# A change to a kernel

A Trainium2 kernel in raw Bass. Each change is traced through the code before it is run; then its result is given, and at the end why.

## The inputs

From the reference program:

~~~python
D_MODEL = 2048
BATCH = 1
SEQ = 512
DEPTH = 2
N_A_LAYERS = DEPTH // 2
N_B_LAYERS = DEPTH - N_A_LAYERS
EPS = 1e-6
ROPE_THETA = 500000.0
Q_BLOCK = 128
NEG = -1e30
MLA_HEADS = 16
MLA_Q_LORA = 512
MLA_KV_LORA = 512
MLA_NOPE = 128
MLA_ROPE = 64
MLA_QK = MLA_NOPE + MLA_ROPE
MLA_V = 128
MLA_WIDTH = MLA_HEADS * MLA_V
MLA_IN = MLA_Q_LORA + MLA_KV_LORA + MLA_ROPE + MLA_WIDTH
SWA_HEADS = 32
SWA_KV_HEADS = 8
SWA_GROUP = SWA_HEADS // SWA_KV_HEADS
SWA_HEAD_DIM = 64
SWA_ROPE = SWA_HEAD_DIM // 4
SWA_WINDOW = 128
SWA_WIDTH = SWA_HEADS * SWA_HEAD_DIM
SWA_KV_WIDTH = SWA_KV_HEADS * SWA_HEAD_DIM
SWA_IN = 2 * SWA_WIDTH
kernel_name = 'yoco_mla_swa_sink_hybrid'
_drawn_inputs = setup_inputs
def setup_inputs(seed: int = 0) -> dict:
    key = jax.random.key(seed)
    ks = jax.random.split(key, 24)
    f32 = jnp.float32
    def w(k, shape, fan_in):
        return jax.random.normal(k, shape, f32) * (fan_in ** -0.5)
    def gain(k, shape):
        return 1.0 + 0.02 * jax.random.normal(k, shape, f32)
    nA, nB = N_A_LAYERS, N_B_LAYERS
    x = jax.random.normal(ks[0], (BATCH, SEQ, D_MODEL), f32)
    offsets = jax.random.randint(ks[1], (BATCH, 1), 0, 4096, dtype=jnp.int32)
    positions = offsets + jnp.arange(SEQ, dtype=jnp.int32)[None, :]
    return {
        'x': x,
        'positions': positions,
        'a_norm': gain(ks[2], (nA, D_MODEL)),
        'a_w_in': w(ks[3], (nA, D_MODEL, MLA_IN), D_MODEL),
        'a_q_latent_norm': gain(ks[4], (nA, MLA_Q_LORA)),
        'a_w_q_up': w(ks[5], (nA, MLA_Q_LORA, MLA_HEADS * MLA_QK), MLA_Q_LORA),
        'a_kv_latent_norm': gain(ks[6], (nA, MLA_KV_LORA)),
        'a_w_kv_up': w(ks[7], (nA, MLA_KV_LORA, MLA_HEADS * (MLA_NOPE + MLA_V)), MLA_KV_LORA),
        'a_q_head_norm': gain(ks[8], (nA, MLA_QK)),
        'a_k_head_norm': gain(ks[9], (nA, MLA_QK)),
        'a_w_o': w(ks[10], (nA, MLA_WIDTH, D_MODEL), MLA_WIDTH),
        'kv_norm': gain(ks[11], (D_MODEL,)),
        'kv_w': w(ks[12], (D_MODEL, 2 * SWA_KV_WIDTH), D_MODEL),
        'kv_k_head_norm': gain(ks[13], (SWA_HEAD_DIM,)),
        'b_norm': gain(ks[14], (nB, D_MODEL)),
        'b_w_in': w(ks[15], (nB, D_MODEL, SWA_IN), D_MODEL),
        'b_q_head_norm': gain(ks[16], (nB, SWA_HEAD_DIM)),
        'b_sinks': 0.5 * jax.random.normal(ks[17], (nB, SWA_HEADS), f32),
        'b_w_o': w(ks[18], (nB, SWA_WIDTH, D_MODEL), SWA_WIDTH),
    }
def setup_inputs(seed=0):
    import zlib
    import numpy as np
    out = dict(_drawn_inputs(seed))
    spreads = {}
    factors = {'a_norm': 8.0,
     'a_q_latent_norm': 8.0,
     'a_kv_latent_norm': 8.0,
     'a_q_head_norm': 8.0,
     'a_k_head_norm': 8.0,
     'kv_norm': 8.0,
     'kv_k_head_norm': 8.0,
     'b_norm': 8.0,
     'b_q_head_norm': 8.0,
     'b_sinks': 196.972}
    for name, (base, spread) in spreads.items():
        noise = np.random.default_rng([zlib.crc32(name.encode()), seed]).standard_normal(out[name].shape)
        drawn = base * np.exp(spread * noise) if base else spread * noise
        out[name] = __import__('jax').numpy.asarray(drawn.astype(out[name].dtype))
    for name, factor in factors.items():
        out[name] = (out[name] * factor).astype(out[name].dtype)
    return out
~~~

## The kernel

This version passes the check below. Parts that the changes do not touch are left out, as marked.

~~~python
from contextlib import ExitStack
import concourse.bass as bass
from concourse import mybir
import numpy as np
ALU = mybir.AluOpType
ACT = mybir.ActivationFunctionType
F32 = mybir.dt.float32
F32R = mybir.dt.float32r
BF16 = mybir.dt.bfloat16
I32 = mybir.dt.int32
AX_X = mybir.AxisListType.X
P = 128
S = 512
TT = S // P
D = 2048
KD = D // P
# ... lines 17 to 19 left out
TWO_PI = 2.0 * np.pi
A_HEADS = 16
LORA = 512
KL = LORA // P
NOPE = 128
ROPE = 64
QK = NOPE + ROPE
VD = 128
KVW = NOPE + VD
A_SCALE = QK ** -0.5
A_GATE0 = 2 * LORA + ROPE
B_HEADS = 32
B_KV = 8
B_GRP = B_HEADS // B_KV
HD = 64
# ... lines 35 to 63 left out
PT_OFF = [0, 512, 896, 1152]
PT_W = [S - P * t for t in range(TT)]
# ... lines 66 to 69 left out
def two_pi_parts():
    parts, rest = [], TWO_PI
    for _ in range(3):
# ... lines 73 to 86 left out
def trunk(nc, x, positions, a_norm, a_w_in, a_q_latent_norm, a_w_q_up, a_kv_latent_norm, a_w_kv_up,
          a_q_head_norm, a_k_head_norm, a_w_o, kv_norm, kv_w, kv_k_head_norm, b_norm, b_w_in,
          b_q_head_norm, b_sinks, b_w_o, og_a_dram, og_b_dram, out):
    with ExitStack() as ctx:
        base = (nc.sbuf_base + 31) // 32 * 32
        ctx.enter_context(nc.sbuf_tensor("arena", [P, ARENA // 4], F32))
        def place(offset, *buffers):
            made = []
            for name, shape, dt in buffers:
                width = int(np.prod(shape[1:])) * (2 if dt == BF16 else 4)
                made.append(nc.alloc_sbuf_tensor_at(name, shape, dt, offset=base + offset))
                offset += (width + 31) // 32 * 32
            assert offset <= ARENA - 64, (buffers[-1][0], offset)
            return *made, offset
        (x_hi, x_lo, w_hi, w_lo, raw, ident, ident_bf, mask, ones, gcol, g_qn, g_kn, g_bk, g_bq, sink,
         rope_cc, rope_ss, r_bc, rx, rx2, latm, lat, ssx, ms, ss8, m8, r8, nmx, den, esk, rden, sk4,
         em, exps, sq_acc, sqt, junk, free) = place(
            0, ("x_hi", [P, KD, S], F32R), ("x_lo", [P, KD, S], F32R), ("w_hi", [P, RING, BW], F32R),
            ("w_lo", [P, RING, BW], F32R), ("raw", [P, NRAW, UW], F32), ("ident", [P, P], F32),
            ("ident_bf", [P, P], BF16), ("mask", [P, 2 * P], BF16), ("ones", [P, P], F32),
            ("gcol", [P, 56], F32), ("g_qn", [P, QK], F32), ("g_kn", [P, QK], F32), ("g_bk", [P, HD], F32),
            ("g_bq", [P, HD], F32), ("sink", [P, 2, B_HEADS], F32), ("rope_cc", [P, TT, ROPE], F32),
            ("rope_ss", [P, TT, ROPE], F32), ("r_bc", [P, S], F32), ("rx", [P, TT], F32),
            ("rx2", [P, TT], F32), ("latm", [P, 8], F32), ("lat", [P, 8], F32), ("ssx", [P, TT], F32),
            ("ms", [P, 8], F32), ("ss8", [P, 32], F32), ("m8", [P, 32], F32), ("r8", [P, 32], F32),
            ("nmx", [P, 16], F32), ("den", [P, 16], F32), ("esk", [P, 16], F32), ("rden", [P, 16], F32),
# ... lines 113 to 144 stand in the diff
        ft_ps = [bank("ft_ps0"), bank("ft_ps1")]
        gate_ps, o_ps = bank("gate_ps"), bank("o_ps")
        s_ps = [bank("s_ps0"), bank("s_ps1")]
        t_ps = [bank("t_ps0"), bank("t_ps1")]
        pv_ps = [o_ps, gate_ps]
        def sem(name):
            return ctx.enter_context(nc.semaphore(name))
        ld = [sem(f"ld{n}") for n in range(NRAW)]
        ld_x = [sem(f"ld_x{t}") for t in range(TT)]
        s_small, s_small2, s_chain_p, s_chain_d = sem("s_small"), sem("s_small2"), sem("s_chain_p"), sem("s_chain_d")
        s_scaled, s_hi, s_lo, s_ft = sem("s_scaled"), sem("s_hi"), sem("s_lo"), sem("s_ft")
        s_const, s_rows, s_rows_t, s_gcol = sem("s_const"), sem("s_rows"), sem("s_rows_t"), sem("s_gcol")
        s_red, s_sin, s_tab = sem("s_red"), sem("s_sin"), sem("s_tab")
        s_xt, s_xhi, s_xlo, s_ssx, s_rx = sem("s_xt"), sem("s_xhi"), sem("s_xlo"), sem("s_ssx"), sem("s_rx")
        s_csq, s_chi, s_clo, s_cacc = sem("s_csq"), sem("s_chi"), sem("s_clo"), sem("s_cacc")
        s_krrow, s_krt, s_kr, s_krrot, s_em = sem("s_krrow"), sem("s_krt"), sem("s_kr"), sem("s_krrot"), sem("s_em")
        s_statp, s_latm, s_lat = sem("s_statp"), sem("s_latm"), sem("s_lat")
        s_diag, s_rbp, s_rbc = sem("s_diag"), sem("s_rbp"), sem("s_rbc")
        s_score, s_max, s_exp, s_rden, s_pn = sem("s_score"), sem("s_max"), sem("s_exp"), sem("s_rden"), sem("s_pn")
        s_up, s_upev, s_m8, s_r8, s_norm = sem("s_up"), sem("s_upev"), sem("s_m8"), sem("s_r8"), sem("s_norm")
        s_krope, s_qprod, s_qrope, s_vcur = sem("s_krope"), sem("s_qprod"), sem("s_qrope"), sem("s_vcur")
        s_pt, s_pt_a, s_pt_d = sem("s_pt"), sem("s_pt_a"), sem("s_pt_d")
        s_qk, s_qk_a, s_qk_d = sem("s_qk"), sem("s_qk_a"), sem("s_qk_d")
        s_pv, s_gate, s_tanh, s_silu, s_og, s_ogst = (sem("s_pv"), sem("s_gate"), sem("s_tanh"), sem("s_silu"),
                                                      sem("s_og"), sem("s_ogst"))
        s_res, s_x1, s_x1sq, s_x1hi, s_x1lo, s_acc = (sem("s_res"), sem("s_x1"), sem("s_x1sq"), sem("s_x1hi"),
                                                      sem("s_x1lo"), sem("s_acc"))
        s_r1 = sem("s_r1")
        s_ftt, s_ftr, s_fev = sem("s_ftt"), sem("s_ftr"), sem("s_fev")
        s_ksq, s_kred, s_km, s_kpow, s_kn, s_kprod, s_kro = (sem("s_ksq"), sem("s_kred"), sem("s_km"), sem("s_kpow"),
                                                             sem("s_kn"), sem("s_kprod"), sem("s_kro"))
# ... lines 176 to 182 stand in the diff
        s_ptb, s_ptb_a, s_ptb_d, s_pvb = sem("s_ptb"), sem("s_ptb_a"), sem("s_ptb_d"), sem("s_pvb")
        s_gb, s_tb, s_lb, s_ogb, s_ogbst = sem("s_gb"), sem("s_tb"), sem("s_lb"), sem("s_ogb"), sem("s_ogbst")
        s_yr, s_y, s_ytr, s_yev = sem("s_yr"), sem("s_y"), sem("s_ytr"), sem("s_yev")
        s_st = [sem("s_st0"), sem("s_st1")]
        def blk(t, w):
            return t.rearrange("p (r w) -> p r w", w=w)
# ... lines 189 to 194 left out
        def _(sp):
            def load(c, more, per, dst_w, src):
# ... lines 197 to 200 left out
                sp.dma_start(blk(raw[:, c % NRAW, 0:n], dst_w), src).then_inc(ld[c % NRAW], 16)
# ... lines 202 to 241 left out
            for n in range(10):
                w, col = (w_in_b, n - 4) if n in (4, 5) else (w_kv, n if n < 4 else n - 2)
# ... lines 244 to 246 left out
            def body_b(g, last):
                for r in range(2):
                    load_tile(2 * (B_B + 2 + r) + OGU - 8, g, 2, w_in_b, (2 * g - 2 + r) * P + B_GATE0)
                for r in range(2):
                    col = (2 * g + r) * P + B_GATE0 if last else (2 * g + 2 + r) * P
# ... lines 252 to 283 left out
        def _(pool):
# ... lines 285 to 289 left out
            def scale(c, more, per, col, w, skip=0):
# ... lines 291 to 331 left out
            for r in range(2):
                ins = nc.gpsimd.tensor_tensor(latm[:, 4 * r:4 * r + 4], latm[:, 4 * r:4 * r + 4], rx2[:, :], ALU.mult)
# ... lines 334 to 336 left out
            for r in range(2):
                ins = nc.gpsimd.tensor_tensor(lat[:, 4 * r:4 * r + 4], latm[:, 4 * r:4 * r + 4], rx[:, :], ALU.mult)
            ins.then_inc(s_lat, 1)
            def rope_a(src, dst, prod_sem, prod, out_sem):
# ... lines 341 to 346 left out
                nc.gpsimd.tensor_tensor(dst, a_p1[:, :, :], a_p2[:, :, :], ALU.add).then_inc(out_sem, 1)
            pool.wait_ge(s_kr, 1)
            pool.wait_ge(s_tab, 1)
            link(nc.gpsimd.tensor_tensor(kr_g[:, :, :], kr[:, :, :],
                                         g_kn[:, NOPE:QK].unsqueeze(1).to_broadcast([P, TT, ROPE]), ALU.mult))
            chain[0] += 1
            rope_a(kr_g[:, :, :], kr_rot[:, :, :], s_chain_p, chain[0], s_krrot)
            pool.wait_ge(s_krrot, 1)
            def norm_a(i):
# ... lines 356 to 362 stand in the diff
                rope_a(a_tok[:, :, NOPE:QK], a_tok[:, :, NOPE:QK], s_qprod, i + 1, s_qrope)
            def p_norm(h, t):
                pool.wait_ge(s_rden, 4 * h + t + 1)
                w = P * (t + 1)
                v = prob[:, P_OFF[t]:P_OFF[t] + w]
# ... lines 368 to 370 left out
            scale(2 * B_G0, 0, 1, 0, P)
            nc.gpsimd.tensor_copy(v_cur[:, :, :], a_tok[:, :, 2 * QK:2 * QK + VD]).then_inc(s_vcur, 1)
# ... lines 373 to 424 left out
            def norm_b(g, tiles):
# ... lines 426 to 428 left out
                for r in range(2):
                    ins = nc.gpsimd.tensor_copy(k_dup[:, :, r * HD:(r + 1) * HD], kvb[:, :, bass.ds(g * HD, HD)])
# ... lines 431 to 470 left out
        def _(act):
            def copy(dst, src):
                return nc.scalar.activation(dst, src, ACT.Copy)
# ... lines 474 to 508 left out
            nc.scalar.activation(rope_cc[:, :, 0:ROPE // 2], red_c[:, :, :], ACT.Sin).then_inc(s_sin, 1)
            def latent(l, j, r):
# ... lines 511 to 514 left out
                copy(c_hi[:, n, :], ft_ps[r][:, :]).then_inc(s_chi, 1)
            for l in range(2):
                for j in range(4):
# ... lines 518 to 521 left out
                    elif n == 9:
                        hi(2 * B_UP0, 0, 1, 1, KL * QK, 0, s_ft, ft_done(7))
                        hi(2 * B_UP0 + 1, 0, 1, 1, UW, 0, s_ft, ft_done(7))
            def up_out(i, t):
# ... lines 526 to 543 stand in the diff
                nc.scalar.activation(prob[:, P_OFF[t]:P_OFF[t] + w], s_ps[t % 2][:, 0:w], ACT.Exp,
                                     bias=nmx[:, t:t + 1], accum_out=den[:, t:t + 1]).then_inc(s_exp, 1)
            def pt_out(h):
                for kt in (0, 2):
                    act.wait_ge(s_pt, 4 * h + kt + 1)
                    copy(prob_t[:, PT_OFF[kt]:PT_OFF[kt] + PT_W[kt]], t_ps[0][:, 0:PT_W[kt]]).then_inc(s_pt_a, 1)
            def tanh_a(h):
                act.wait_ge(s_gate, h + 1)
                nc.scalar.activation(silu[:, :], gate[:, :], ACT.Tanh, scale=0.5).then_inc(s_tanh, 1)
            act.wait_ge(s_lat, 1)
            for t in range(TT):
# ... lines 555 to 562 stand in the diff
                up_out(i, 0)
                exps_a(h, 0)
# ... lines 565 to 571 left out
                up_out(i, 3)
                if not last:
# ... lines 574 to 582 stand in the diff
            h = A_HEADS - 1
            exps_a(h, 0)
            hi(2 * B_GL, 0, 1, 0, UW, 0, s_up, 4 * A_HEADS)
            exps_a(h, 1)
            hi(2 * B_GL + 1, 0, 1, 0, UW, 0, s_up, 4 * A_HEADS)
# ... lines 588 to 590 left out
            def hi_og(u0, j0, j1):
                for j in range(j0, j1):
                    c = og_unit(u0, j)
                    act.wait_ge(ld[c % NRAW], loads(c))
                    copy(og_hi[:, 2 * j:2 * j + 2, :], blk(raw[:, c % NRAW, :], S)).then_inc(s_hi, 1)
# ... lines 596 to 601 left out
            def x1_out(j, r):
# ... lines 603 to 605 left out
                copy(x_hi[:, j, :], sqt[:, r, :]).then_inc(s_x1hi, 1)
            act.wait_ge(s_acc, 1)
            for r in range(2):
                act.wait_ge(s_x1, r + 1)
                nc.scalar.activation((silu if r else gate)[:, :], sqt[:, r, :], ACT.Square).then_inc(s_x1sq, 1)
                copy(x_hi[:, r, :], sqt[:, r, :]).then_inc(s_x1hi, 1)
# ... lines 612 to 619 left out
            def ft_out(n, f, r, first=False):
                act.wait_ge(s_ft, ft_done(f))
                if not first:
                    act.wait_ge(s_ftr, n - 1)
# ... lines 624 to 633 stand in the diff
                    hi_tile(2 * (B_KQV + n + 2) + OGU, 0, 1, 1 - n % 2, UNSCALED, F_KQV + 3 + n)
                if n == 8:
                    kt_out(0)
                    qt_out(0)
            def exps_b(c, hh):
                act.wait_ge(s_nmb, c + 1)
                for n in range(TT):
                    if n == 0:
                        src, dst = s_ps[0][:, 0:P], probb[:, 0, P:2 * P]
                    else:
                        src = (s_ps[0][:, P:3 * P], s_ps[1][:, 0:2 * P], s_ps[1][:, 2 * P:4 * P])[n - 1]
# ... lines 645 to 647 left out
                nc.scalar.activation(esk[:, 4 * hh:4 * hh + 4], nmx[:, 4 * hh:4 * hh + 4], ACT.Exp,
                                     bias=sk4[:, 1, hh:hh + 1]).then_inc(s_expb, 1)
            def ptb_out(c):
                act.wait_ge(s_ptb, 2 * c + 1)
                copy(probb_t[:, 0:S], t_ps[0][:, :]).then_inc(s_ptb_a, 1)
            def tanh_b(n):
                act.wait_ge(s_gb, n + 1)
                nc.scalar.activation(silu[:, :], gate[:, :], ACT.Tanh, scale=0.5).then_inc(s_tb, 1)
# ... lines 656 to 711 left out
        def _(dve):
# ... lines 713 to 751 left out
            for t in range(TT):
                ins = nc.vector.tensor_scalar(angle[:, t, :], inv[:, :], pos[:, t:t + 1], None, ALU.mult)
            link(ins)
            for quarter, dst in ((0.0, red_s), (0.25, red_c)):
                link(nc.vector.tensor_scalar(turn[:, :, :], angle[:, :, :], 1.0 / TWO_PI, quarter, ALU.mult, ALU.add))
                link(nc.vector.tensor_scalar(turn[:, :, :], turn[:, :, :], MAGIC, MAGIC, ALU.add, ALU.subtract))
                src = angle
                for part in two_pi_parts():
                    link(nc.vector.scalar_tensor_tensor(out=red[:, :, :], in0=turn[:, :, :], scalar=-part,
                                                        in1=src[:, :, :], op0=ALU.mult, op1=ALU.add))
                    src = red
# ... lines 763 to 787 left out
            def spread(count):
                for t in range(TT):
                    ins = nc.vector.tensor_scalar(diag[:, t, :], ident[:, :], rx[:, t:t + 1], None, ALU.mult)
                ins.then_inc(s_diag, 1)
            dve.wait_ge(s_ft, ft_done(8))
            nc.vector.tensor_copy(kr_row[:, :], ft_ps[0][0:ROPE, :]).then_inc(s_krrow, 1)
            dve.wait_ge(s_statp, 1)
            nc.vector.tensor_copy(latm[:, :], t_ps[1][:, 0:8]).then_inc(s_latm, 1)
# ... lines 796 to 798 left out
            nc.vector.tensor_tensor(kr[:, :, :], blk(t_ps[0][:, 0:TT * ROPE], ROPE),
                                    rx[:, :].unsqueeze(2).to_broadcast([P, TT, ROPE]), ALU.mult).then_inc(s_kr, 1)
# ... lines 801 to 804 left out
            link(nc.vector.tensor_tensor(sq_kr, kr[:, :, :], kr[:, :, :], ALU.mult))
            link(nc.vector.tensor_reduce(em[:, 4:8], sq_kr, AX_X, ALU.add))
            nc.vector.tensor_scalar(em[:, 4:8], em[:, 4:8], 1.0 / QK, EPS, ALU.mult, ALU.add).then_inc(s_em, 1)
            def means_a(i):
                dve.wait_ge(s_upev, 4 * i + 4)
                nc.vector.scalar_tensor_tensor(out=m8[:, 0:8], in0=ss8[:, 0:8], scalar=1.0 / QK, in1=em[:, :],
                                               op0=ALU.mult, op1=ALU.add).then_inc(s_m8, 1)
            def norm_a(i):
                dve.wait_ge(s_r8, i + 1)
# ... lines 814 to 829 stand in the diff
                                        negate=True).then_inc(s_max, 1)
            def rden_a(h, t):
                dve.wait_ge(s_exp, 4 * h + t + 1)
                nc.vector.reciprocal(rden[:, t:t + 1], den[:, t:t + 1]).then_inc(s_rden, 1)
            def pt_out(h, kt):
                dve.wait_ge(s_pt, 4 * h + kt + 1)
                nc.vector.tensor_copy(prob_t[:, PT_OFF[kt]:PT_OFF[kt] + PT_W[kt]],
                                      t_ps[1][:, 0:PT_W[kt]]).then_inc(s_pt_d, 1)
# ... lines 838 to 851 left out
            means_a(0)
# ... lines 853 to 860 stand in the diff
                max_a(h, 1)
# ... lines 862 to 870 left out
                if not last:
                    lo(2 * B_UP1, i, 1, 0, KL * QK)
                    lo(2 * B_UP1 + 1, i, 1, 0, UW)
                pt_out(h, 1)
# ... lines 875 to 883 stand in the diff
            body_a(A_HEADS - 1, True)
            h = A_HEADS - 1
# ... lines 886 to 896 left out
            def lo_og(u0, j0, j1):
                for j in range(j0, j1):
                    c = og_unit(u0, j)
# ... lines 900 to 906 stand in the diff
            dve.wait_ge(s_score, 4 * A_HEADS)
# ... lines 908 to 942 left out
            nc.vector.tensor_copy(latm[:, 0:TT], t_ps[1][:, 0:TT]).then_inc(s_latm, 1)
# ... lines 944 to 949 left out
            def means_b(g):
# ... lines 951 to 954 left out
                nc.vector.tensor_scalar(m8[:, 0:16], ss8[:, 0:16], 1.0 / HD, EPS, ALU.mult, ALU.add).then_inc(s_qm, 1)
            def norm_b(g):
                v = q_tok[:, :, :].rearrange("p t (h d) -> p (t h) d", d=HD)
                dve.wait_ge(s_qpow, g + 1)
                nc.vector.tensor_tensor(v, v, r8[:, 0:16].unsqueeze(2).to_broadcast([P, 16, HD]),
                                        ALU.mult).then_inc(s_qs, 1)
# ... lines 961 to 973 stand in the diff
                if n == 1:
                    dve.wait_ge(s_rbp, 2)
                    nc.vector.tensor_copy(r_bc[:, :], gate_ps[:, :]).then_inc(s_rbc, 1)
                elif n == 4:
                    dve.wait_ge(s_ksq, 1)
                    nc.vector.tensor_reduce(ss8[:, :], ksq[:, :, :].rearrange("p t (h d) -> p (t h) d", d=HD), AX_X,
                                            ALU.add).then_inc(s_kred, 1)
                    dve.wait_ge(s_kred, 1)
                    nc.vector.tensor_scalar(m8[:, :], ss8[:, :], 1.0 / HD, EPS, ALU.mult, ALU.add).then_inc(s_km, 1)
                elif n == 5:
                    dve.wait_ge(s_kpow, 1)
                    for t in range(TT):
# ... lines 986 to 988 left out
                        ins = nc.vector.tensor_tensor(v, v, g_bk[:, :].unsqueeze(1).to_broadcast([P, B_KV, HD]), ALU.mult)
                    ins.then_inc(s_kn, 1)
# ... lines 991 to 1019 left out
            def sinks_b(g):
                for r in range(2):
                    ins = nc.vector.tensor_copy(sk4[:, r, :], sink[:, r, bass.ds(g * B_GRP, B_GRP)])
# ... lines 1023 to 1036 left out
            def body_b(g):
# ... lines 1038 to 1053 left out
                ft_tok(9 + 2 * g, 1, q_tok[:, :, P:2 * P])
# ... lines 1055 to 1057 left out
                means_b(g)
                max_b(c + 3, 3)
# ... lines 1060 to 1069 stand in the diff
                body_b(g)
            c0, n0 = 4 * B_KV - 4, 2 * B_KV - 2
# ... lines 1072 to 1082 left out
            dve.wait_ge(s_qt, 2 * B_KV)
            dve.wait_ge(s_kt, B_KV)
# ... lines 1085 to 1108 left out
        def _(pe):
            pe.sem_inc(s_ft, RING)
            def split_mm(dst, hi_a, lo_a, hi_b, lo_b, first, last):
                nc.tensor.matmul(dst, hi_a, hi_b, start=first, stop=False)
                nc.tensor.matmul(dst, hi_a, lo_b, start=False, stop=False)
                return nc.tensor.matmul(dst, lo_a, hi_b, start=False, stop=last)
            def tile(dst, slot, src_hi, src_lo, k0, k1):
                for k in range(k0, k1):
                    w = slice(k * P, (k + 1) * P)
                    mm = split_mm(dst[:, :], w_hi[:, slot, w], w_lo[:, slot, w], src_hi[:, k, :], src_lo[:, k, :],
# ... lines 1119 to 1130 left out
            for n in range(4 * TT):
# ... lines 1132 to 1136 left out
                for f in range(4):
                    mm = nc.tensor.transpose(banks[n % 4][:, f * P:(f + 1) * P],
# ... lines 1139 to 1150 left out
            def token_sums(n, count):
                for r in range(n):
                    for t in range(TT):
                        mm = nc.tensor.matmul(t_ps[1][:, 4 * r + t:4 * r + t + 1], sq_acc[:, r, t * P:(t + 1) * P],
                                              ones[:, 0:1], start=True, stop=True)
                mm.then_inc(s_statp, 1)
            def spread():
                for t in range(TT):
                    mm = nc.tensor.matmul(gate_ps[:, t * P:(t + 1) * P], ones[:, :], diag[:, t, :], start=True, stop=True)
# ... lines 1160 to 1164 left out
            for t in range(TT):
                mm = nc.tensor.transpose(t_ps[0][:, t * ROPE:(t + 1) * ROPE], kr_row[:, t * P:(t + 1) * P],
                                         ident[0:ROPE, 0:ROPE])
            mm.then_inc(s_krt, 1)
            pe.wait_ge(s_diag, 1)
            spread()
            def up(i, t, slot):
# ... lines 1172 to 1174 left out
                tok = slice(t * P, (t + 1) * P)
                for k in range(KL):
                    w = slice(k * QK, (k + 1) * QK)
                    split_mm(dst[:, 0:QK], c_hi[:, k, tok], c_lo[:, k, tok], w_hi[:, slot, w], w_lo[:, slot, w],
                             k == 0, k == KL - 1)
                for k in range(KL):
                    w = slice(UW + k * KVW, UW + (k + 1) * KVW)
                    mm = split_mm(dst[:, QK:QK + KVW], c_hi[:, KL + k, tok], c_lo[:, KL + k, tok], w_hi[:, slot, w],
# ... lines 1183 to 1198 stand in the diff
                for t in range(kt, TT):
                    mm = nc.tensor.transpose(t_ps[kt % 2][:, (t - kt) * P:(t - kt + 1) * P],
                                             prob[:, P_OFF[t] + kt * P:P_OFF[t] + (kt + 1) * P], ident[:, :])
                mm.then_inc(s_pt, 1)
            def pv(h, kt):
                mm = nc.tensor.matmul(o_ps[:, kt * P:S], v_cur[:, kt, :], prob_t[:, PT_OFF[kt]:PT_OFF[kt] + PT_W[kt]],
                                      start=kt == 0, stop=kt == TT - 1)
                if kt == TT - 1:
                    mm.then_inc(s_pv, 1)
# ... lines 1208 to 1213 left out
            pe.wait_ge(s_kr, 1)
            pe.wait_ge(s_norm, 1)
# ... lines 1216 to 1230 stand in the diff
            def gate_and_probs(h, c, more, slot):
                split_ready(c, more, 1)
# ... lines 1233 to 1246 left out
            def body_a(i, last):
# ... lines 1248 to 1254 left out
                pe.wait_ge(s_norm, i + 1)
                qk(i, 0)
# ... lines 1257 to 1270 stand in the diff
            h = A_HEADS - 1
            for t in range(TT):
                attend_a(h, t)
            gate_and_probs(h, 2 * B_GL, 0, 0)
            pe.wait_ge(s_vcur, A_HEADS)
            for kt in range(TT):
                pv(h, kt)
# ... lines 1278 to 1283 left out
            pe.wait_ge(s_upev, 4 * A_HEADS)
# ... lines 1285 to 1291 left out
            def transpose_tile(n, r):
                pe.wait_ge(s_ftt, n + 1)
                for t in range(TT):
                    mm = nc.tensor.transpose(t_ps[r][:, t * P:(t + 1) * P], ftt[:, r, t * P:(t + 1) * P], ident[:, :])
# ... lines 1296 to 1315 left out
            def kt(g):
                for t in range(TT):
                    mm = nc.tensor.transpose(t_ps[0][:, t * P:(t + 1) * P], k_dup[:, t, :], ident[:, :])
# ... lines 1319 to 1325 stand in the diff
                r = n % 2
                pe.wait_ge(s_ftt, n - 1)
# ... lines 1328 to 1335 left out
            tile(ft_ps[1], 0, x_hi, x_lo, 8, 11)
            pe.wait_ge(s_kdup, 1)
# ... lines 1338 to 1360 stand in the diff
                for kb in (0, 1) if r == 0 else (2, 3):
                    at = kb % 2 * 2 * P
                    mm = nc.tensor.transpose(t_ps[r][:, at:at + P], probb[:, kb, P:2 * P], ident[:, :])
                    if kb < TT - 1:
                        mm = nc.tensor.transpose(t_ps[r][:, at + P:at + 2 * P], probb[:, kb + 1, 0:P], ident[:, :])
                mm.then_inc(s_ptb, 1)
            def pvb(c, hh):
                part = slice(HD * (hh % 2), HD * (hh % 2) + HD)
                dst = pv_ps[hh // 2]
                pe.wait_ge(s_ptb_a, c + 1)
                pe.wait_ge(s_ptb_d, c + 1)
                for n in range(TT):
                    mm = nc.tensor.matmul(dst[part, n * P:(n + 1) * P], v_g[:, n, :],
                                          probb_t[:, 2 * n * P:(2 * n + 1) * P], start=True, stop=n == 0)
                    if n:
                        mm = nc.tensor.matmul(dst[part, n * P:(n + 1) * P], v_g[:, n - 1, :],
                                              probb_t[:, (2 * n - 1) * P:2 * n * P], start=False, stop=True)
# ... lines 1378 to 1385 stand in the diff
                    dst = ft_ps[j % 2]
                    score_b(c + j, j)
                    if j >= 2:
                        pe.wait_ge(s_ftt, 9 + 2 * g + j - 2)
# ... lines 1390 to 1394 left out
                    if j == 2:
                        pe.wait_ge(s_ptb_d, c + 2)
# ... lines 1397 to 1401 left out
                    tile(dst, slot, x_hi, x_lo, 6, 8)
# ... lines 1403 to 1410 stand in the diff
                    tile(dst, slot, x_hi, x_lo, 11, 13)
                    pe.wait_ge(s_pnb, c + j + 1)
                    if j == 1:
                        pe.wait_ge(s_fev, 9 + 2 * g)
# ... lines 1415 to 1422 stand in the diff
                    if j == 0:
                        pe.wait_ge(s_vg, g)
                    pvb(c + j, j)
# ... lines 1426 to 1433 stand in the diff
                if k0 < 8 < k1:
# ... lines 1435 to 1462 left out
            def y_transpose(n, r):
                pe.wait_ge(s_y, n + 1)
                for t in range(TT):
                    mm = nc.tensor.transpose(t_ps[r][:, t * P:(t + 1) * P], sqt[:, r, t * P:(t + 1) * P], ident[:, :])
# ... lines 1467 to 1497 left out
        args.append(nc.dram_tensor(n, (KD, P, S), _mybir.dt.float32, kind="Internal").ap())
# ... lines 1499 to 1502 left out
~~~

## The check

Each version is built for the chip and then run in the instruction-level simulator with its race detector on. The run must end, and the outputs must be finite and agree with the reference within bounds. A version can fail by a data race, a semaphore race, a deadlock, NaN or inf, wrong values, a read of memory that it has not written, or a refusal by the build. The simulator fills memory that was never written with NaN and refuses most reads of bytes that still belong to an earlier tile.

## Change 1, to the kernel above

~~~diff
--- before.py
+++ after.py
@@ -113,32 +113,33 @@
             ("sk4", [P, 2, B_GRP], F32), ("em", [P, 8], F32), ("exps", [P, 32], F32),
             ("sq_acc", [P, 2, S], F32), ("sqt", [P, 2, S], F32), ("junk", [P, S], F32))
         c_hi, c_lo, a0 = place(free, ("c_hi", [P, 2 * KL, S], F32R), ("c_lo", [P, 2 * KL, S], F32R))
-        a_tok, a_p1, a_p2, q_t, k_t, qr_t, kr_t, prob, prob_t, v_cur, a1 = place(
+        a_tok, a_p1, a_p2, q_hi, q_lo, k_hi, k_lo, qr_s, kr_h, kr_l, prob, prob_t, v_cur, a1 = place(
             a0, ("a_tok", [P, TT, 2 * QK + VD], F32), ("a_p1", [P, TT, ROPE], F32),
-            ("a_p2", [P, TT, ROPE], F32), ("q_t", [P, S], F32),
-            ("k_t", [P, S], F32), ("qr_t", [ROPE, S], F32), ("kr_t", [ROPE, S], F32),
+            ("a_p2", [P, TT, ROPE], F32), *((n, [P, S], F32R) for n in ("q_hi", "q_lo", "k_hi", "k_lo")),
+            ("qr_s", [P, S], F32R), ("kr_h", [P, S], F32R), ("kr_l", [P, S], F32R),
             ("prob", [P, 1280], F32), ("prob_t", [P, 1280], F32), ("v_cur", [P, TT, VD], F32))
+        K0 = QK + ROPE
         x_tok, x1 = place(a0, ("x_tok", [P, TT, D], F32))
-        tail = max(a1, x1)
+        live = free + 8 * KD * S * 3 // 4
+        tail = max(a1, x1, live + 41 * 512)
         gate, silu, og, a2 = place(tail, ("gate", [P, S], F32), ("silu", [P, S], F32), ("og", [P, S], F32))
-        kr_g, kr_rot, _ = place(a2, ("kr_g", [P, TT, ROPE], F32), ("kr_rot", [P, TT, ROPE], F32))
+        kr_rot, _ = place(a2, ("kr_rot", [P, TT, ROPE], F32))
         g_row, pos_row, pos_rowf, pos, inv, turn, red, fix, angle, red_s, red_c, _ = place(
             tail, ("g_row", [56, P], F32), ("pos_row", [TT, P], I32), ("pos_rowf", [TT, P], F32),
             ("pos", [P, TT], F32), ("inv", [P, ROPE // 2], F32),
             *((n, [P, TT, ROPE // 2], F32) for n in ("turn", "red", "fix", "angle", "red_s", "red_c")))
         diag, kr_row, _ = place(tail, ("diag", [P, TT, P], F32), ("kr_row", [ROPE, S], F32))
-        kr, _ = place(tail + 4 * 2 * S, ("kr", [P, TT, ROPE], F32))
+        kr, kr_g, _ = place(tail + 4 * 2 * S, ("kr", [P, TT, ROPE], F32), ("kr_g", [P, TT, ROPE], F32))
         og_hi, og_lo, og_end = place(free, ("og_hi", [P, KD, S], F32R), ("og_lo", [P, KD, S], F32R))
         assert og_end <= tail
         kvb, ftt, ksq, p1, p2, p3, p4, q_tok, k_dup, b0 = place(
             free, ("kvb", [P, TT, 2 * B_KV * HD], F32), ("ftt", [P, 2, S], F32), ("ksq", [P, TT, S], F32),
             *((f"p{n}", [P, TT, B_KV, BH], F32) for n in range(1, 5)), ("q_tok", [P, TT, B_GRP * HD], F32),
             ("k_dup", [P, TT, 2 * HD], F32))
-        live = free + 8 * KD * S - 14 * 1024 - 512
         assert b0 <= live
-        k_tg, q_t2, probb, probb_t, v_g, b1 = place(
-            live, ("k_tg", [P, S], F32), ("q_t2", [P, 2, S], F32), ("probb", [P, TT, 2 * P], F32),
-            ("probb_t", [P, 7 * P], F32), ("v_g", [P, TT, HD], F32))
+        k_h, k_l, q_st, probb, probb_t, v_g, b1 = place(
+            live, ("k_h", [P, S], F32R), ("k_l", [P, S], F32R), ("q_st", [P, B_GRP, S], F32R),
+            ("probb", [P, TT, 2 * P], F32), ("probb_t", [P, 7 * P], F32), ("v_g", [P, TT, HD], F32))
         assert b1 <= tail
         def bank(name):
             return ctx.enter_context(nc.psum_tensor(name, [P, S], F32))
@@ -176,7 +177,7 @@
         s_qsq, s_qred, s_qm, s_qpow, s_qs, s_qn = (sem("s_qsq"), sem("s_qred"), sem("s_qm"), sem("s_qpow"),
                                                    sem("s_qs"), sem("s_qn"))
         s_qp, s_qro, s_kdup, s_vg = sem("s_qp"), sem("s_qro"), sem("s_kdup"), sem("s_vg")
-        s_kt, s_kt_a, s_qt, s_qt_a, s_qt_d = sem("s_kt"), sem("s_kt_a"), sem("s_qt"), sem("s_qt_a"), sem("s_qt_d")
+        s_kt, s_kt_a, s_kt_d, s_qt, s_qt_a, s_qt_d = sem("s_kt"), sem("s_kt_a"), sem("s_kt_d"), sem("s_qt"), sem("s_qt_a"), sem("s_qt_d")
         s_sb, s_mxb, s_skb, s_nmb, s_expb, s_denb, s_rdb, s_pnb = (
             sem("s_sb"), sem("s_mxb"), sem("s_skb"), sem("s_nmb"), sem("s_expb"), sem("s_denb"), sem("s_rdb"),
             sem("s_pnb"))
@@ -356,7 +357,7 @@
                 pool.wait_ge(s_m8, i + 1)
                 nc.gpsimd.tensor_tensor(r8[:, 0:8], m8[:, 0:8], exps[:, 0:8], ALU.pow).then_inc(s_r8, 1)
                 pool.wait_ge(s_r8, i + 1)
-                nc.gpsimd.tensor_tensor(a_tok[:, :, NOPE + QK:2 * QK], kr_rot[:, :, :],
+                nc.gpsimd.tensor_tensor(a_tok[:, :, QK:K0], kr_rot[:, :, :],
                                         r8[:, 4:8].unsqueeze(2).to_broadcast([P, TT, ROPE]),
                                         ALU.mult).then_inc(s_krope, 1)
                 pool.wait_ge(s_norm, i + 1)
@@ -526,18 +527,20 @@
                 act.wait_ge(s_up, 4 * i + t + 1)
                 src = ft_ps[t % 2]
                 nc.scalar.activation(a_tok[:, t, 0:QK], src[:, 0:QK], ACT.Copy, scale=lat[:, t:t + 1])
-                kv = blk(a_tok[:, t, NOPE:NOPE + 2 * QK], QK)[:, :, ROPE:QK]
-                nc.scalar.activation(kv, blk(src[:, QK:QK + KVW], NOPE), ACT.Copy, scale=lat[:, 4 + t:5 + t])
+                nc.scalar.activation(a_tok[:, t, K0:K0 + KVW], src[:, QK:QK + KVW], ACT.Copy, scale=lat[:, 4 + t:5 + t])
                 nc.scalar.activation(sqt[:, t % 2, 0:QK], src[:, 0:QK], ACT.Square, scale=lat[:, t:t + 1],
                                      accum_out=ss8[:, t:t + 1])
                 nc.scalar.activation(sqt[:, t % 2, QK:QK + NOPE], src[:, QK:QK + NOPE], ACT.Square, scale=lat[:, 4 + t:5 + t],
                                      accum_out=ss8[:, 4 + t:5 + t]).then_inc(s_upev, 1)
-            def q_out(i):
-                act.wait_ge(s_qk, 4 * i + 1)
-                copy(q_t[:, :], t_ps[0][:, :]).then_inc(s_qk_a, 1)
-            def qr_out(i):
-                act.wait_ge(s_qk, 4 * i + 3)
-                copy(qr_t[:, :], t_ps[0][0:ROPE, :]).then_inc(s_qk_a, 1)
+            def qk_high(i):
+                act.wait_ge(s_qk, 3 * i + 1)
+                copy(q_hi[:, :], t_ps[0][:, :]).then_inc(s_qk_a, 1)
+                act.wait_ge(s_qk, 3 * i + 2)
+                copy(k_hi[:, :], t_ps[1][:, :]).then_inc(s_qk_a, 1)
+                act.wait_ge(s_qk, 3 * i + 3)
+                copy(qr_s[0:ROPE, :], s_ps[0][0:ROPE, :]).then_inc(s_qk_a, 1)
+                copy(kr_h[ROPE:P, :], s_ps[0][ROPE:P, :]).then_inc(s_qk_a, 1)
+                copy(kr_h[0:ROPE, :], s_ps[0][ROPE:P, :]).then_inc(s_qk_a, 1)
             def exps_a(h, t):
                 act.wait_ge(s_max, 4 * h + t + 1)
                 w = P * (t + 1)
@@ -555,8 +558,7 @@
                 up_out(0, t)
             hi(2 * B_UP1, 0, 1, 0, KL * QK, 0, s_ft, ft_done(8))
             hi(2 * B_UP1 + 1, 0, 1, 0, UW, 0, s_ft, ft_done(8))
-            q_out(0)
-            qr_out(0)
+            qk_high(0)
             def body_a(i, last):
                 h = i - 1
                 act.wait_ge(s_vcur, i)
@@ -574,9 +576,8 @@
                     hi(2 * B_UP1, i, 1, 0, KL * QK, 0, s_up, 4 * i + 4)
                     hi(2 * B_UP1 + 1, i, 1, 0, UW, 0, s_up, 4 * i + 4)
                 pt_out(h)
-                q_out(i)
+                qk_high(i)
                 tanh_a(h)
-                qr_out(i)
             with act.Fori(1, A_HEADS - 1) as i:
                 body_a(i, False)
             body_a(A_HEADS - 1, True)
@@ -624,10 +625,12 @@
                 copy(ftt[:, r, :], ft_ps[r][:, :]).then_inc(s_ftt, 1)
             def kt_out(g):
                 act.wait_ge(s_kt, g + 1)
-                copy(k_tg[:, :], t_ps[0][:, :]).then_inc(s_kt_a, 1)
+                copy(k_h[:, :], t_ps[0][:, :]).then_inc(s_kt_a, 1)
             def qt_out(g):
-                act.wait_ge(s_qt, 2 * g + 1)
-                copy(q_t2[:, 0, :], t_ps[0][:, :]).then_inc(s_qt_a, 1)
+                for r in range(2):
+                    act.wait_ge(s_qt, 2 * g + r + 1)
+                    copy(q_st[0:HD, 2 * r, :], s_ps[r][0:HD, :])
+                    copy(q_st[HD:P, 2 * r + 1, :], s_ps[r][HD:P, :]).then_inc(s_qt_a, 1)
             for n in range(10):
                 ft_out(n, F_KQV + n, n % 2, n < 2)
                 if n < 9:
@@ -814,16 +817,22 @@
                 for t in range(TT):
                     nc.vector.scalar_tensor_tensor(out=a_tok[:, t, 0:QK], in0=a_tok[:, t, 0:QK],
                                                    scalar=r8[:, t:t + 1], in1=g_qn[:, :], op0=ALU.mult, op1=ALU.mult)
-                    ins = nc.vector.scalar_tensor_tensor(out=a_tok[:, t, QK:QK + NOPE], in0=a_tok[:, t, QK:QK + NOPE],
+                    ins = nc.vector.scalar_tensor_tensor(out=a_tok[:, t, K0:K0 + NOPE], in0=a_tok[:, t, K0:K0 + NOPE],
                                                          scalar=r8[:, 4 + t:5 + t], in1=g_kn[:, 0:NOPE],
                                                          op0=ALU.mult, op1=ALU.mult)
                 ins.then_inc(s_norm, 1)
-            def k_out(i):
-                dve.wait_ge(s_qk, 4 * i + 2)
-                nc.vector.tensor_copy(k_t[:, :], t_ps[1][:, :]).then_inc(s_qk_d, 1)
-            def kr_out(i):
-                dve.wait_ge(s_qk, 4 * i + 4)
-                nc.vector.tensor_copy(kr_t[:, :], t_ps[1][0:ROPE, :]).then_inc(s_qk_d, 1)
+            def rest(dst, src, high):
+                return nc.vector.tensor_tensor(dst, src, high.bitcast(F32), ALU.subtract)
+            def qk_low(i):
+                dve.wait_ge(s_qk_a, 5 * i + 1)
+                rest(q_lo[:, :], t_ps[0][:, :], q_hi[:, :])
+                dve.wait_ge(s_qk_a, 5 * i + 2)
+                rest(k_lo[:, :], t_ps[1][:, :], k_hi[:, :])
+                dve.wait_ge(s_qk_a, 5 * i + 3)
+                rest(qr_s[ROPE:P, :], s_ps[0][0:ROPE, :], qr_s[0:ROPE, :])
+                dve.wait_ge(s_qk_a, 5 * i + 4)
+                rest(kr_l[ROPE:P, :], s_ps[0][ROPE:P, :], kr_h[ROPE:P, :])
+                rest(kr_l[0:ROPE, :], s_ps[0][ROPE:P, :], kr_h[ROPE:P, :]).then_inc(s_qk_d, 1)
             def max_a(h, t):
                 dve.wait_ge(s_score, 4 * h + t + 1)
                 nc.vector.tensor_reduce(nmx[:, t:t + 1], s_ps[t % 2][:, 0:P * (t + 1)], AX_X, ALU.max,
@@ -853,8 +862,7 @@
             norm_a(0)
             lo(2 * B_UP1, 0, 1, 0, KL * QK)
             lo(2 * B_UP1 + 1, 0, 1, 0, UW)
-            k_out(0)
-            kr_out(0)
+            qk_low(0)
             def body_a(i, last):
                 h = i - 1
                 max_a(h, 0)
@@ -875,9 +883,8 @@
                 norm_a(i)
                 pt_out(h, 3)
                 gate_a(h)
-                k_out(i)
+                qk_low(i)
                 silu_a(h)
-                kr_out(i)
                 og_a(h)
             with dve.Fori(1, A_HEADS - 1) as i:
                 body_a(i, False)
@@ -900,7 +907,7 @@
                     dve.wait_ge(s_hi, c + 1)
                     nc.vector.tensor_tensor(og_lo[:, 2 * j:2 * j + 2, :], blk(raw[:, c % NRAW, :], S),
                                             og_hi[:, 2 * j:2 * j + 2, :].bitcast(F32), ALU.subtract).then_inc(s_lo, 1)
-            dve.wait_ge(s_qk, 4 * A_HEADS)
+            dve.wait_ge(s_qk, 3 * A_HEADS)
             dve.wait_ge(s_vcur, A_HEADS)
             lo_og(U_OGA, 0, 2)
             pt_out(h, 1)
@@ -961,13 +968,19 @@
                 dve.wait_ge(s_qs, g + 1)
                 nc.vector.tensor_tensor(v, v, g_bq[:, :].unsqueeze(1).to_broadcast([P, 16, HD]),
                                         ALU.mult).then_inc(s_qn, 1)
-            def qt_out(g):
-                dve.wait_ge(s_qt, 2 * g + 2)
-                nc.vector.tensor_copy(q_t2[:, 1, :], t_ps[1][:, :]).then_inc(s_qt_d, 1)
+            def kt_out(g):
+                dve.wait_ge(s_kt_a, g + 1)
+                rest(k_l[:, :], t_ps[0][:, :], k_h[:, :]).then_inc(s_kt_d, 1)
+            def qt_out(g, r):
+                dve.wait_ge(s_qt_a, 2 * g + r + 1)
+                rest(q_st[HD:P, 2 * r, :], s_ps[r][0:HD, :], q_st[0:HD, 2 * r, :])
+                rest(q_st[0:HD, 2 * r + 1, :], s_ps[r][HD:P, :], q_st[HD:P, 2 * r + 1, :]).then_inc(s_qt_d, 1)
             for n in range(10):
                 dst, col = (q_tok, n - 4) if n in (4, 5) else (kvb, n if n < 4 else n - 2)
                 if n == 9:
-                    qt_out(0)
+                    kt_out(0)
+                    for r in range(2):
+                        qt_out(0, r)
                 ft_tok(n, n % 2, dst[:, :, col * P:(col + 1) * P])
                 if n < 9:
                     lo_tile(2 * (B_KQV + n + 2) + OGU, 0, 1, 1 - n % 2)
@@ -1060,10 +1073,12 @@
                 gate_b(2 * g - 2, f0 + 2, 0)
                 norm_b(g)
                 prob_b(c + 3, 3)
+                kt_out(g)
                 og_b(2 * g - 2, 0, 4 * g - 2)
                 lo_tile(2 * B_B + OGU, g, 2, 1)
-                qt_out(g)
+                qt_out(g, 0)
                 ptb_out(c + 3)
+                qt_out(g, 1)
                 gate_b(2 * g - 1, f0 + 3, 1)
                 og_b(2 * g - 1, 1, 4 * g)
             with dve.Fori(1, B_KV) as g:
@@ -1183,16 +1198,17 @@
                                   w_lo[:, slot, w], k == 0, k == KL - 1)
                 mm.then_inc(s_up, 1)
             def qk(i, n):
-                col, w = ((0, NOPE), (QK, NOPE), (NOPE, ROPE), (QK + NOPE, ROPE))[n]
+                col, dst = ((0, t_ps[0]), (K0, t_ps[1]), (NOPE, s_ps[0]))[n]
                 for t in range(TT):
-                    mm = nc.tensor.transpose(t_ps[n % 2][0:w, t * P:(t + 1) * P], a_tok[:, t, col:col + w], ident[:, :])
+                    mm = nc.tensor.transpose(dst[:, t * P:(t + 1) * P], a_tok[:, t, col:col + P], ident[:, :])
                 mm.then_inc(s_qk, 1)
             def score(h, t):
                 w = P * (t + 1)
                 tok = slice(t * P, w)
                 dst = s_ps[t % 2]
-                nc.tensor.matmul(dst[:, 0:w], q_t[:, tok], k_t[:, 0:w], start=True, stop=False)
-                nc.tensor.matmul(dst[:, 0:w], qr_t[:, tok], kr_t[:, 0:w], start=False, stop=False)
+                split_mm(dst[:, 0:w], q_hi[:, tok], q_lo[:, tok], k_hi[:, 0:w], k_lo[:, 0:w], True, False)
+                nc.tensor.matmul(dst[:, 0:w], qr_s[:, tok], kr_h[:, 0:w], start=False, stop=False)
+                nc.tensor.matmul(dst[:, 0:w], qr_s[:, tok], kr_l[:, 0:w], start=False, stop=False)
                 nc.tensor.matmul(dst[:, tok], ident_bf[:, :], mask[:, P:2 * P], start=False,
                                  stop=True).then_inc(s_score, 1)
             def pt(h, kt):
@@ -1216,15 +1232,12 @@
             qk(0, 0)
             qk(0, 1)
             pe.wait_ge(s_qrope, 1)
-            pe.wait_ge(s_qk_a, 1)
+            pe.wait_ge(s_krope, 1)
             qk(0, 2)
-            pe.wait_ge(s_krope, 1)
-            pe.wait_ge(s_qk_d, 1)
-            qk(0, 3)
             def attend_a(h, t):
                 if t == 0:
-                    pe.wait_ge(s_qk_a, 2 * h + 2)
-                    pe.wait_ge(s_qk_d, 2 * h + 2)
+                    pe.wait_ge(s_qk_a, 5 * h + 5)
+                    pe.wait_ge(s_qk_d, h + 1)
                 if t >= 2:
                     pe.wait_ge(s_exp, 4 * h + t - 1)
                 score(h, t)
@@ -1257,14 +1270,11 @@
                 qk(i, 1)
                 pe.wait_ge(s_vcur, i)
                 pv(h, 0)
+                pv(h, 1)
                 pe.wait_ge(s_qrope, i + 1)
-                pe.wait_ge(s_qk_a, 2 * i + 1)
-                pv(h, 1)
+                pe.wait_ge(s_krope, i + 1)
                 qk(i, 2)
-                pe.wait_ge(s_krope, i + 1)
-                pe.wait_ge(s_qk_d, 2 * i + 1)
                 pv(h, 2)
-                qk(i, 3)
                 pv(h, 3)
             with pe.Fori(1, A_HEADS) as i:
                 body_a(i, False)
@@ -1319,7 +1329,7 @@
                 mm.then_inc(s_kt, 1)
             def qt(g, r):
                 for t in range(TT):
-                    mm = nc.tensor.transpose(t_ps[r][:, t * P:(t + 1) * P], q_tok[:, t, r * P:(r + 1) * P], ident[:, :])
+                    mm = nc.tensor.transpose(s_ps[r][:, t * P:(t + 1) * P], q_tok[:, t, r * P:(r + 1) * P], ident[:, :])
                 mm.then_inc(s_qt, 1)
             pe.wait_ge(s_latm, 2)
             for n in range(2, 10):
@@ -1338,23 +1348,21 @@
             pe.wait_ge(s_fev, 9)
             kt(0)
             tile(ft_ps[1], 0, x_hi, x_lo, 11, 14)
-            pe.wait_ge(s_kt_a, 1)
             pe.wait_ge(s_qro, 1)
             qt(0, 0)
             qt(0, 1)
             tile(ft_ps[1], 0, x_hi, x_lo, 14, KD)
-            pe.wait_ge(s_qt_d, 1)
+            pe.wait_ge(s_ftt, 10)
             transpose_tile(9, 1)
             def score_b(c, hh):
-                part = slice(HD * (hh % 2), HD * (hh % 2) + HD)
                 for n in range(TT):
                     lo_k = max(n - 1, 0) * P
                     hi_k = (n + 1) * P
                     w = hi_k - lo_k
                     at = (0, P, 0, 2 * P)[n]
                     dst = s_ps[n // 2][:, at:at + w]
-                    nc.tensor.matmul(dst, q_t2[part, hh // 2, n * P:(n + 1) * P], k_tg[part, lo_k:hi_k],
-                                     start=True, stop=False)
+                    nc.tensor.matmul(dst, q_st[:, hh, n * P:(n + 1) * P], k_h[:, lo_k:hi_k], start=True, stop=False)
+                    nc.tensor.matmul(dst, q_st[:, hh, n * P:(n + 1) * P], k_l[:, lo_k:hi_k], start=False, stop=False)
                     mm = nc.tensor.matmul(dst, ident_bf[:, :], mask[:, 2 * P - w:2 * P], start=False, stop=True)
                 mm.then_inc(s_sb, 1)
             def ptb(c, r):
@@ -1378,8 +1386,8 @@
                 mm.then_inc(s_pvb, 1)
             def body_b(g):
                 c = 4 * g - 4
-                pe.wait_ge(s_qt_a, g)
-                pe.wait_ge(s_qt_d, g)
+                pe.wait_ge(s_qt_d, 2 * g)
+                pe.wait_ge(s_kt_d, g)
                 for j in range(4):
                     slot = (j + 1) % 2
                     u = 2 * B_B + 2 * j + OGU - 8
@@ -1403,8 +1411,7 @@
                     split_ready(u + 1, g, 2)
                     tile(dst, slot, x_hi, x_lo, 8, 11)
                     if j == 3:
-                        pe.wait_ge(s_kt_a, g + 1)
-                        pe.wait_ge(s_ptb_d, c + 3)
+                        pe.wait_ge(s_expb, c + 4)
                         pe.wait_ge(s_qro, g + 1)
                         qt(g, 0)
                         qt(g, 1)
@@ -1415,8 +1422,7 @@
                     if j == 2:
                         pe.wait_ge(s_fev, 10 + 2 * g)
                     if j == 3:
-                        pe.wait_ge(s_qt_a, g + 1)
-                        pe.wait_ge(s_qt_d, g + 1)
+                        pe.wait_ge(s_kt_d, g + 1)
                     ptb(c + j, 0)
                     ptb(c + j, 1)
                     tile(dst, slot, x_hi, x_lo, 13, KD)
@@ -1426,8 +1432,8 @@
             with pe.Fori(1, B_KV) as g:
                 body_b(g)
             c0 = 4 * B_KV - 4
-            pe.wait_ge(s_qt_a, B_KV)
-            pe.wait_ge(s_qt_d, B_KV)
+            pe.wait_ge(s_qt_d, 2 * B_KV)
+            pe.wait_ge(s_kt_d, B_KV)
             def gate_tile(r, k0, k1):
                 if k0 % 8 == 0:
                     split_ready(2 * (B_GLB + r) + OGU + k0 // 8, 0, 1)
~~~

### Trace

1. Hunks in order.
   - Buffers: `q_t`, `k_t`, `qr_t`, `kr_t` become seven F32R buffers. `live` and `tail` move, `kr_g` moves to `tail+5K`, and `k_tg`, `q_t2` become `k_h`, `k_l`, `q_st`.
   - `s_kt_d` is new.
   - Pool writes k-rope at a_tok columns 192:256.
   - ACT: `up_out` writes 256:512. `qk_high` makes five increments of `s_qk_a`. `kt_out` and `qt_out` write the highs.
   - DVE: `norm_a` columns move. `qk_low` makes one `s_qk_d`. The `s_qk` tail wait becomes 48. `kt_out` and `qt_out(g, r)` write the lows.
   - PE: three `qk` transposes go into t_ps[0], t_ps[1], s_ps[0]. Scores use split operands. `qt` goes into s_ps. Waits are reworked.

2. Is the a_tok layout consistent? q is at 0:192, k-rope at 192:256, k-nope at 256:384 and v at 384:512. `K0` = 256 and K0+KVW = 512, the row width 2*192+128. `v_cur` still reads `2 * QK:2 * QK + VD` = 384:512. `norm_a` covers 0:192 and 256:384. `qk` n=2 takes columns 128:256, which gives q-rope on partitions 0:64 and k-rope on 64:128. The layout holds.

3. Is the score algebra whole? Nope: hi·hi, hi·lo, lo·hi. Rope: `qr_s` stacks high over low, `kr_h` holds k high twice and `kr_l` holds k low twice, so two K=128 matmuls give all four products. In B, head 2r has its high on 0:64 and low on 64:128, and head 2r+1 has them reversed. The k tile comes from `k_dup`, equal in both halves. Values agree.

4. Operand rules. `rest` takes one PSUM input and one SBUF input, so the limit of one PSUM tensor input for VectorE is met. Outputs are 4-byte SBUF. Partition starts are 0 or 64. Every partition of `qr_s`, `kr_h`, `kr_l`, `q_st` is written before PE reads it: `qr_s[0:ROPE]` by ACT, `qr_s[ROPE:P]` by DVE, both halves of `kr_h` by ACT, both of `kr_l` by DVE.

5. Space, relative to `free`. c_hi and c_lo end at 32K. Then a_tok 8K, a_p1 and a_p2 2K, four 2K buffers, three 2K buffers, prob 5K, prob_t 5K, v_cur 2K: a1 = 68K. `live` = 48K. B takes 2+2+8+4+3.5+1 = 20.5K, so b1 = 68.5K, equal to `live + 41 * 512`. The assertion holds exactly. The old tail was 64K with an end at 72K; the new end is 68.5+6+1 = 75.5K. ARENA stands in lines left out, so 3.5K of growth cannot be tested.

6. Overlays at the end of A. `lo_og(U_OGA, 0, 2)` writes 32K to 40K, only a_tok, after `s_qk` 48 (3 × 16) and `s_vcur` 16. Later j = 2 to 5 cover q/k buffers up to 56K where old q/k and prob lay; `s_score` is awaited before them. j = 6, 7 cover prob and prob_t where prob_t and v_cur lay. No looser need appears. `kr_g` now shares bytes with `og`, but its last read precedes `s_krrot`, hence before `s_qrope` and any pv or og write.

7. WAR on `q_hi`. ACT waits `s_qk` 3i+1, signalled by PE after the scores of head i-1; matmuls complete in order. That closes it. s_ps[0] before `qk(i, 2)`: the exps of h are needed for p_norm and pt, which precede `pv(h, 0)`. After it, `attend_a` waits `s_qk_a` 5h+5 and `s_qk_d` h+1. For h=0 these are 5 and 1, for h=7 40 and 8, for h=15 80 and 16. Totals match.

8. Do ACT and DVE meet on a bank in `qk_high` and `qk_low`? Take i=0.
   - ACT copy 1 reads t_ps[0]. DVE reads it only after `s_qk_a` ≥ 1, while ACT is at t_ps[1]. Clean.
   - After 2, DVE reads t_ps[1] while ACT is at s_ps[0]. Different banks.
   - After 3, DVE reads `s_ps[0][0:ROPE, :]`, quadrants 0 and 1, while ACT copy 4 reads partitions 64:128, quadrants 2 and 3. The Trainium skill's PSUM page says different quadrants of one bank run clean.
   - After 4, `dve.wait_ge(s_qk_a, 5 * i + 4)` passes and DVE reads `s_ps[0][ROPE:P, :]`. ACT's fifth instruction, `copy(kr_h[0:ROPE, :], s_ps[0][ROPE:P, :])`, follows copy 4 directly and reads the same bank and the same quadrants. Does any wait separate them? ACT has none between copies 4 and 5, and DVE does not wait for 5i+5.
   
   So two engines read bank × quadrants 2 and 3 of s_ps[0] unordered. The PSUM page counts ScalarE-read with VectorE-read as a collision, with wrong data returned. Middle trip i=8: DVE passes at 44, ACT's copy 5 gives 45. Last trip i=15: 79 against 80. The pattern is the same. In SBUF nothing collides: copy 5 writes `kr_h[0:ROPE]` and DVE reads `kr_h[ROPE:P]`.

9. Could timing hide it? DVE's subtraction after count 3 starts with ACT copy 4, both 512 columns wide. DVE's next one then overlaps copy 5. No ordering edge exists either way.

10. B prologue. `kt(0)` fills t_ps[0], `qt(0, r)` fills s_ps. ACT at n == 8 copies, DVE at n == 9 subtracts after `s_kt_a` 1 and `s_qt_a` 1, 2. In `qt_out` ACT increments after both halves of a bank, so DVE does not share that bank. `transpose_tile(9, 1)` waits `s_ftt` 10 and `s_fev` 9 came earlier.

11. B body. g=1: c=0, `s_qt_d` 2, `s_kt_d` 1 from the prologue. `qt(g)` waits `s_expb` c+4 = 4, so the exps of chunk 3 have left s_ps. `ptb(c+3, 0)` waits `s_kt_d` 2; DVE does `kt_out(1)` after `prob_b(c+3, 3)`, before `ptb_out(c+3)`. t_ps[1] is freed by `pvb(c+2)` waiting `s_ptb_d` c+3. g=4 gives 8 and 4, g=7 gives 14 and 7, and the final waits are 16 and 8. The ACT body stands in lines left out; DVE and PE show no cycle.

12. Weighing. Values, counts and overlays close. ARENA stays unseen. The one open place is step 8: from the first head, ACT's fifth copy and DVE's `kr_l` subtractions read the same bank and quadrants of s_ps[0] with nothing ordering them. It is read against read, so it counts only if the checker follows the hardware's rule; the forecast is a PSUM bank conflict.

Verdict before the run: it fails with a data race (chance of passing: 46 in 100).

### Result

The version failed with a data race.

~~~text
PsumBankConflict: PSUM bank conflict (core 0): DVE READ(s_ps0) and the earlier Activation READ(s_ps0) both use PSUM bank 4, partitions 64-95, and nothing orders them: the earlier instruction is Activation instruction #92 and engine DVE is only synchronized with Activation instructions through #91.
Prior Instruction I-1265 : ACT Activation out=[dt.float32r@kr_h_96_set:[[512, 64], [1, 512]]] in=[dt.float32@s_ps0_set+32768:[[512, 64], [1, 512]], 0, 1, 0] func=ActivationFunctionType.Copy  update:S[s_qk_a]++1
Current Instruction I-2172 : DVE TensorTensor wait:S[s_qk_a]>=4 out=[dt.float32r@kr_l_97_set+32768:[[512, 64], [1, 512]]] in=[dt.float32@s_ps0_set+32768:[[512, 64], [1, 512]], dt.float32@kr_h_96_set+32768:[[512, 64], [1, 512]]] op=AluOpType.subtract 
Prior Instruction Traceback:
  File
~~~

## Trying a fix

Step 8 found it: Activation #92 is `copy(kr_h[0:ROPE, :], s_ps[0][ROPE:P, :])`, while DVE's `S[s_qk_a]>=4` covers only #91. One repair is to order both `kr_l` subtractions after that fifth copy. Only `qk_low` has the slip; `kt_out` and `qt_out` wait for each bank's last ACT read.

~~~diff
--- before.py
+++ after.py
@@ -831,5 +831,5 @@
                 dve.wait_ge(s_qk_a, 5 * i + 3)
                 rest(qr_s[ROPE:P, :], s_ps[0][0:ROPE, :], qr_s[0:ROPE, :])
-                dve.wait_ge(s_qk_a, 5 * i + 4)
+                dve.wait_ge(s_qk_a, 5 * i + 5)
                 rest(kr_l[ROPE:P, :], s_ps[0][ROPE:P, :], kr_h[ROPE:P, :])
                 rest(kr_l[0:ROPE, :], s_ps[0][ROPE:P, :], kr_h[ROPE:P, :]).then_inc(s_qk_d, 1)
~~~

The wait becomes 5, 45 and 80 for i = 0, 8 and 15, so DVE touches partitions 64 to 127 of `s_ps[0]` only after both ACT reads. ACT waits for nothing from DVE between copies 4 and 5, so no cycle arises, and no count or space total moves. The subtraction after count 3 stays in other quadrants. The risk is a second fault hidden so far, in the end overlays, ARENA or the B body, where lines are left out. Chance of passing: 80 in 100.

The patched version passed the check.

The run confirms the repair under the check, though not on a chip. Waiting for 5i+5 cures the fault: both `kr_l` subtractions now follow ACT's last read of those partitions. It gives up only the overlap of ACT's fifth copy with DVE's next subtraction, which was the collision itself. The subtraction into `qr_s[ROPE:P]` keeps its wait for 5i+3, and the split operands stay. No second fault showed.

## Why change 1 failed

Bank and quadrant decide the case. The Trainium skill's PSUM page counts ScalarE and VectorE reads of one bank and quadrant as a collision, reads against reads included.

Before the change these lines were safe because the engines kept to different banks: ACT's `q_out` and `qr_out` read `t_ps[0]`, and DVE's `k_out` and `kr_out` read `t_ps[1]`.

A chip is exposed too: overlapping reads raise the collision error and mostly return wrong data. This kernel on a chip: not run.

The trace in hindsight. The forecast before the run was right, and steps 8 and 12 decided it. Step 8's counts hold on recount for i=0, 8 and 15. Step 12 left open whether the checker counts read against read; the message shows that it does. Step 5 left ARENA open and did not test `assert b0 <= live`, although `live` fell from 49.5K to 48K above `free`; the build reached the simulator, so both held. Step 9's overlap is an estimate, not shown by the message. Step 11 rested partly on the left-out ACT body; the patched version passed with that body unchanged.

To carry over. When a change adds an access by one engine to a PSUM bank and quadrant behind the access whose increment releases another engine, check that something also orders the added access against the other engine's accesses to that bank and quadrant, even when both only read.
